# A change to a kernel

A Trainium2 kernel in raw Bass. Each change is traced through the code before it is run; then its result is given, and at the end why.

## The inputs

From the reference program:

~~~python
D_MODEL = 1024
BATCH = 1
SEQ = 256
DEPTH = 2
N_HEADS_MLA = 8
MLA_QK_NOPE = 64
MLA_QK_ROPE = 32
MLA_V = 64
MLA_Q_RANK = 768
MLA_KV_RANK = 256
MLA_QK = MLA_QK_NOPE + MLA_QK_ROPE
N_HEADS_SB = 8
SB_HEAD = 64
N_HEADS_MOBA = 8
MOBA_HEAD = 64
MOBA_BLOCK = 256
MOBA_TOPK = 3
MOBA_Q_CHUNK = 32
Q_BLOCK = 128
ROPE_THETA = 500000.0
PARTIAL_ROPE_DIM = MOBA_HEAD // 4
D_FF = 4 * D_MODEL
N_BRANCH = 3
EPS = 1e-6
NEG_INF = -1e30
W_MLA = N_HEADS_MLA * MLA_V
W_SB = N_HEADS_SB * SB_HEAD
W_MOBA = N_HEADS_MOBA * MOBA_HEAD
IN_SPLITS = (MLA_Q_RANK, MLA_KV_RANK, MLA_QK_ROPE, 3 * W_SB, 3 * W_MOBA, N_BRANCH * D_MODEL)
D_IN = sum(IN_SPLITS)
SPLIT_POINTS = [int(v) for v in np.cumsum(IN_SPLITS)[:-1]]
N_A_LAYERS = DEPTH // 2
N_B_LAYERS = DEPTH - N_A_LAYERS
N_DENSE = (DEPTH + 1) // 2
N_MOE = DEPTH // 2
ROPE_THETA_2 = 10000.0
LN_EPS = 1e-5
DN_ALPHA = (2.0 * DEPTH) ** 0.25
DN_BETA = (8.0 * DEPTH) ** -0.25
RET_HEADS = 4
RET_DK = D_MODEL // RET_HEADS
NSA_HEADS = 16
def setup_inputs(seed=0):
    out = dict(first_inputs(seed))
    for name, value in second_inputs(seed + 1).items():
        if name != "x":
            out[name + "_2"] = value
    return out
def setup_inputs(seed=0):
    import zlib
    import numpy as np
    out = dict(_drawn_inputs(seed))
    spreads = {}
    factors = {'norm1_g': 3.93,
     'q_norm_g': 8.0,
     'kv_norm_g': 8.0,
     'ret_gn_g_2': 17.796,
     'cmp_k_pe_2': 8.0,
     'cmp_k_w1_2': 2.858,
     'cmp_v_pe_2': 3.748}
    for name, (base, spread) in spreads.items():
        noise = np.random.default_rng([zlib.crc32(name.encode()), seed]).standard_normal(out[name].shape)
        drawn = base * np.exp(spread * noise) if base else spread * noise
        out[name] = __import__('jax').numpy.asarray(drawn.astype(out[name].dtype))
    for name, factor in factors.items():
        out[name] = (out[name] * factor).astype(out[name].dtype)
    return out
~~~

## The kernel

This version passes the check below. Parts that the changes do not touch are left out, as marked.

~~~python
from contextlib import ExitStack
import numpy as np
import concourse.bass as bass
from concourse import mybir
F32 = mybir.dt.float32
F32R = mybir.dt.float32r
BF16 = mybir.dt.bfloat16
I32 = mybir.dt.int32
ALU = mybir.AluOpType
ACT = mybir.ActivationFunctionType
AX = mybir.AxisListType.X
P = 128
S = 256
NT = S // P
D = 1024
DEPTH = 2
RING = 4
LEAD = 3
EXPERT_RING = 12
UROWS = 2
UCOLS = 512
USIZE = UROWS * UCOLS
KB = D // P
HD = 64
NH = 8
# ... lines 26 to 38 left out
D_FF2, N_EXP, D_FFE = 2816, 8, 3584
RELU2, SWIGLU, EXPERT = (512, 4, 1, 2), (256, 4, 2, 2), (512, 8, 1, 1)
# ... lines 41 to 46 left out
def modulation_schedule():
    chunks, after, own = [(0, "b", i * 512, i * 512) for i in range(4)], [-2] * FIRST_MODS, [True] * FIRST_MODS
    for l in range(DEPTH):
# ... lines 50 to 54 left out
        rest = [(l, "b", 2 * D + i * 512, 5 * D + i * 512) for i in range(2)]
        if l + 1 < DEPTH:
            rest += [(l + 1, "b", i * 512, i * 512) for i in range(4)]
        chunks += rest
# ... lines 59 to 73 stand in the diff
NSA_UNITS = [(name, int(i)) for name, i in (u.split(".") for u in (
    "kv0.0 kv0.1 kv0.2 kv0.3 q0.0 q0.1 q0.2 q0.3 q1.0 q1.1 v.0 q1.2 v.1 q1.3 v.2 kv1.0 v.3 kv1.1 k.0 kv1.2 k.1 kv1.3 k.2 "
    "gates.0 k.3 kv2.0 kv2.1 kv2.2 kv2.3").split())]
# ... lines 77 to 119 left out
class Counts:
    def __init__(self):
        self.n, self.loops = {}, []
        self.weave, self.pending = {}, None
    def at(self, name, more=0):
        v = self.n.get(name, 0) + more
        for reg, stride in self.loops:
            if stride.get(name):
                v = reg * stride[name] + v
        return v
    def add(self, name, k=1):
        self.n[name] = self.n.get(name, 0) + k
    def slot(self, ahead=0):
        k = self.n.get("unit", 0) + ahead
        v = k // RING
        for reg, stride in self.loops:
            assert stride.get("unit", 0) % RING == 0
            if stride.get("unit"):
                v = reg * (stride["unit"] // RING) + v
# ... lines 139 to 145 stand in the diff
        for reg, stride in self.loops:
            assert stride.get("unit", 0) % size == 0
# ... lines 148 to 153 stand in the diff
        unit = self.n["unit"] - 1
        pieces = self.weave.pop(unit, []) if not self.loops else []
        if self.pending is not None:
# ... lines 157 to 167 left out
SILENT = Silent()
def loop(e, c, n, body):
    before, loops = dict(c.n), c.loops
    c.loops = []
    body(SILENT, 0)
    stride = {k: v - before.get(k, 0) for k, v in c.n.items() if v != before.get(k, 0)}
    c.n, c.loops = dict(before), loops
# ... lines 175 to 183 left out
def program(nc, a, consts, decays, out):
    ctx = ExitStack()
    with ctx:
        def sb(name, shape, dt=F32):
            return ctx.enter_context(nc.sbuf_tensor(name, shape, dt))
        def sem(name):
            return ctx.enter_context(nc.semaphore(name))
        raw = sb("raw", [P, RING, USIZE])
        whi = sb("whi", [P, RING, USIZE], F32R)
        wlo = sb("wlo", [P, RING, USIZE], F32R)
# ... lines 194 to 216 left out
        ps = ctx.enter_context(nc.psum_tensor("ps", [P, 8, 512], F32))
        with ExitStack() as attentions:
            proj = attentions.enter_context(nc.sbuf_tensor("proj", [P, NT, 2560], F32))
            qT = attentions.enter_context(nc.sbuf_tensor("qT", [P, NH, S], F32))
# ... lines 221 to 226 stand in the diff
        onehotT = [sb(f"onehotT{b}", [P, S], F32R) for b in range(2)]
        spare = sb("spare", [P, 3, USIZE])
        eh, el = (sb(f"out_{part}", [P, D], F32R)[:, :] for part in ("hi", "lo"))
        router_h, router_l = (sb(f"router_{part}", [P, KB, N_EXP], F32R)[:, :, :] for part in ("hi", "lo"))
        def k_(name):
            return const[:, CONST_AT[name][0]:CONST_AT[name][1]]
        ident = k_("ident")
        raw_ready = [sem(f"raw_ready{i}") for i in range(RING)]
# ... lines 235 to 240 stand in the diff
        evac_dve = sem("evac_dve")
        t_ready = sem("t_ready")
        t_hi = sem("t_hi")
# ... lines 244 to 279 left out
        expert_raw = ([raw[:, (FIRST_EXPERT_RAW + i) % RING, :] for i in range(RING)] + [mod_b[:, i * USIZE:(i + 1) * USIZE] for i in range(3)]
# ... lines 281 to 332 left out
        NSA_GROUPS = [(s, kind, t, h0, n) for s in range(2) for kind in range(2) for t, h0, n in HEAD_GROUPS]
# ... lines 334 to 340 left out
        now = [route[:, 80:86], route[:, 86:92]]
        cmp_a = route[:, 128:256].rearrange("p (t e f) -> p t e f", t=NT, e=N_EXP)
        cmp_b = route[:, 256:384].rearrange("p (t e f) -> p t e f", t=NT, e=N_EXP)
# ... lines 344 to 349 stand in the diff
            def clear(e):
                e.wait_ge(t_lo, c.at("t", 2))
                e.wait_ge(job_act, c.at("job_a", 1))
# ... lines 353 to 359 left out
            def unit(e, lhs, tiles, k0, banks, width, first, last, blocks=UROWS, at=0):
                slot, _ = c.slot()
                e.wait_ge(split_hi, c.at("unit", 1))
# ... lines 363 to 368 left out
                e.wait_ge(split_lo, c.at("unit", RING + 1))
                for t in range(tiles):
                    for j in range(blocks):
                        w = slice(j * USIZE // blocks, j * USIZE // blocks + width)
                        mm = e.matmul(ps[0:lhs[2], banks[t], at:at + width], lhs[0][:, k0 + j, t * P:t * P + lhs[2]],
                                      wlo[:, slot, w], start=False, stop=last and j == blocks - 1)
                mm.then_inc(unit_used, 1)
                c.add("unit")
                for piece in c.passed():
# ... lines 378 to 393 stand in the diff
                for t in range(NT):
                    for i, (k0, banks, width, first, last, blocks, at) in enumerate(group):
                        for piece in between.get((t, i), ()):
# ... lines 397 to 402 left out
                        mm.then_inc(unit_used, 1)
# ... lines 404 to 407 left out
                def piece(e):
                    source(e)
                    for b in range(0, KB, 4):
                        bank = 6 + c.parity("t")
                        e.wait_ge(t_lo, c.at("t", 1))
                        for j in range(4):
                            tr = e.transpose(ps[:, bank, j * P:(j + 1) * P], src(t, b + j), ident)
                        tr.then_inc(t_ready, 1)
                        c.add("t")
# ... lines 417 to 478 left out
                def piece(e):
                    for h in range(first, first + 2 * n, 2):
                        def fill(e, bank):
                            for j in range(2):
                                for t in range(NT):
                                    tr = e.transpose(ps[0:d, bank, (j * NT + t) * P:(j * NT + t + 1) * P],
                                                     src[:, t, at + (h + j) * d:at + (h + j + 1) * d], ident)
                            return tr
                        side_job(e, fill)
# ... lines 488 to 527 left out
            def side_outputs(v, paired):
                def piece(e):
# ... lines 530 to 533 left out
                    for g, (t, h0, n) in enumerate(HEAD_GROUPS):
                        places = bank_order(n) if paired else list(range(n))
# ... lines 536 to 708 left out
            def column_unit(e, lhs, k0, region, first, last, blocks):
                slot, _ = c.slot()
                width = USIZE // blocks
# ... lines 712 to 736 left out
            def step_in(e, lhs, kind, part, pieces={}):
                wide, _, _, tiles = kind
# ... lines 739 to 745 left out
            def step_out(e, hid, kind, last=False, half=0):
                wide, _, _, tiles = kind
# ... lines 748 to 784 left out
            def mlp(e, src, lhs, hid, width, kind):
                wide, _, pair, tiles = kind
                steps = width // wide
# ... lines 788 to 800 left out
                else:
                    def body(e, i):
                        for half in range(pair):
                            step(e, lhs, hid, kind, half=half)
# ... lines 805 to 811 left out
                def at(w, *pieces):
                    c.weave.setdefault(base + SIDE + w, []).extend(pieces)
                def lat_turns(first):
                    def piece(e):
                        if first == 0:
                            source(e)
                        side_turn(e, lambda t, b: lat[:, t, (first + b) * P:(first + b + 1) * P], 4)
# ... lines 819 to 826 left out
                    def piece(e):
                        source(e)
                        side_turn(e, lambda t, b: work[:, t, (4 * half + b) * P:(4 * half + b + 1) * P], 4)
# ... lines 830 to 906 left out
                def at(i, *pieces):
                    c.weave.setdefault(i, []).extend(pieces)
# ... lines 909 to 979 left out
                def at(i, *pieces):
                    c.weave.setdefault(base + i, []).extend(pieces)
# ... lines 982 to 1056 left out
            def experts(e):
# ... lines 1058 to 1093 left out
                def gather(b):
# ... lines 1095 to 1103 left out
                    def rows(t):
                        return lambda e: job(e, lambda e, bank: e.transpose(ps[:, bank, 0:P],
                                                                            onehot[b][:, t, :].bitcast(F32), ident))
                    return [columns(half, part) for half in range(2) for part in (xth, xtl)] + [rows(t) for t in range(NT)]
                def scatter(b):
                    def part(t, n):
# ... lines 1110 to 1121 left out
                def one_expert(e, b, last=False):
                    now_, next_ = (tuple(gathered[b]) + (P,), tuple(gathered[1 - b]) + (P,))
                    hid = tuple(hidden_e) + (P,)
                    before = {4 + i: [piece] for i, piece in enumerate(scatter(1 - b))}
# ... lines 1126 to 1187 left out
                layer(pe, l)
            retention(pe)
            swiglu_dense(pe)
# ... lines 1191 to 1197 stand in the diff
                if c.expert_slot(ahead):
# ... lines 1199 to 1205 stand in the diff
                    split(e, LEAD)
                    c.add("unit")
                    for piece in c.passed():
# ... lines 1209 to 1211 left out
            def chunk(e, rows, read=None, pieces={}):
# ... lines 1213 to 1219 left out
                e.wait_ge(unit_used, c.at("unit", RING))
                read(e, 2 * side).then_inc(evac_act, 1)
            def side_chunk(e, rows, read=None, pieces={}):
# ... lines 1223 to 1226 left out
                def evacuate(e):
# ... lines 1228 to 1230 left out
                    e.wait_ge(unit_used, through)
# ... lines 1232 to 1240 left out
            def turn(e, hi, blocks, tiles=NT, by_tile=()):
                if by_tile:
                    for t, b in ((t, b) for t in by_tile for b in range(0, blocks, 4)):
# ... lines 1244 to 1246 left out
                        e.activation(hi[:, b:b + 4, t * P:(t + 1) * P], ps[:, bank, :].rearrange("p (b s) -> p b s", b=4),
                                     ACT.Copy).then_inc(t_hi, 1)
                    return
                for b in range(0, blocks, 2):
# ... lines 1251 to 1253 left out
                    e.activation(hi[:, b:b + 2, :].rearrange("p b s -> p (b s)"), ps[:, bank, 0:2 * tiles * P],
                                 ACT.Copy).then_inc(t_hi, 1)
# ... lines 1256 to 1331 left out
                def piece(e):
                    c.add("score")
                    vec(e)
                    for place_ in range(n):
                        at, span = t * NH + h0, slice(place_ * w, (place_ + 1) * w)
                        ex = e.activation(side_p[g % 2][:, span], scores_at[:, span], ACT.Exp, scale=scale,
                                          bias=nmax[:, at + place_:at + place_ + 1],
                                          accum_out=rsum[:, at + place_:at + place_ + 1])
                    ex.then_inc(exp_ready, 1)
                return piece
            def heads_rounded(first):
                def piece(e):
                    c.add("pv")
                    e.wait_ge(pv_ready, c.at("pv"))
                    e.activation(yh[:, first:first + 4, :], heads_at, ACT.Copy).then_inc(head_hi, 1)
# ... lines 1347 to 1362 left out
                def piece(e):
                    c.add("score")
                    vec(e)
                    e.activation(stick_p[g], stick_lb, ACT.Exp).then_inc(prob_ready, 1)
# ... lines 1367 to 1399 left out
            def activate_columns(e, kind):
# ... lines 1401 to 1403 left out
                e.wait_ge(unit_used, c.at("unit", RING))
                e.activation(act_tmp[:, 0, :], ps[:, 0, :], ACT.Silu).then_inc(evac_act, 1)
            def hidden_rounded(e, hi, kind, half):
                n = kind[0] // P
                e.wait_ge(evac_dve, c.at("chunk", 2))
                e.activation(hi[:, half * n:half * n + n, :], hidden_columns[:, 0:n, :], ACT.Copy).then_inc(part_hi, 1)
# ... lines 1410 to 1420 left out
            def activate(e, kind, bank=0):
                wide, tiles = kind[0], kind[3]
                e.wait_ge(unit_used, c.at("unit", RING))
# ... lines 1424 to 1434 left out
            def mlp(e, hi, width, kind, end):
                steps, pair = width // kind[0], kind[2]
# ... lines 1437 to 1440 left out
                if kind is RELU2:
                    for s in range(2, steps):
                        column_step(e, hi, kind, s % 2)
                else:
                    def body(e, i):
# ... lines 1446 to 1452 stand in the diff
                def at(w, *pieces):
                    c.weave.setdefault(base + SIDE + w, []).extend(pieces)
                def lat_squares(first, width, at_):
# ... lines 1456 to 1469 left out
                def keys(t):
                    def piece(e):
                        if t == 0:
                            e.drain()
                            e.wait_ge(evac_dve, c.at("chunk", 2))
                        dst = k_cat[:, t, :].rearrange("p (h d) -> p h d", h=NH)[:, :, 0:HD]
                        src = proj[:, t, 0:1024].rearrange("p (h d) -> p h d", h=NH)[:, :, 0:HD]
                        e.activation(dst, src, ACT.Copy).then_inc(key_ready, 1)
# ... lines 1478 to 1532 left out
                def at(i, *pieces):
                    c.weave.setdefault(i, []).extend(pieces)
# ... lines 1535 to 1559 left out
            def sparse_attention(e):
                base = c.n.get("unit", 0)
                def at(i, *pieces):
                    c.weave.setdefault(base + i, []).extend(pieces)
                def twice_values(e):
                    e.drain()
                    e.wait_ge(evac_dve, c.at("chunk", 2))
                    for t in range(NT):
                        src = proj[:, t, 256:512].rearrange("p (g r d) -> p g r d", g=NSA_G, r=1)
                        e.activation(work[:, t, 512:1024].rearrange("p (g r d) -> p g r d", g=NSA_G, r=2),
                                     src.broadcast_to([P, NSA_G, 2, HD]), ACT.Copy).then_inc(key_ready, 1)
                def rounded(w):
                    def piece(e):
                        vec(e)
                        e.activation(flat_h[w], flat[w], ACT.Copy).then_inc(act_ready, 1)
                    return piece
                def gelu(w):
                    def piece(e):
                        e.wait_ge(unit_used, c.at("unit", RING - 1))
                        e.activation(cmp_hid[w], ps[0:CW, 4 + w, 0:CMP_HID], ACT.Gelu_apprx_tanh).then_inc(hid_ready, 1)
# ... lines 1580 to 1601 left out
                for name, i in NSA_UNITS:
# ... lines 1603 to 1608 left out
                    def evacuate(e, side=side, at_=at_, through=through):
                        e.wait_ge(unit_used, through)
# ... lines 1611 to 1625 left out
            def experts(e):
                turn_second(e)
                e.activation(xth, x[:, :, :], ACT.Copy).then_inc(act_ready, 1)
# ... lines 1629 to 1636 left out
                def output(e):
                    e.wait_ge(unit_used, c.at("unit", RING))
                    for n in range(2):
                        e.activation(eh[:, n * 512:(n + 1) * 512], ps[:, 2 + n, :], ACT.Copy).then_inc(out_hi, 1)
# ... lines 1641 to 1714 left out
        def cmp_jobs(plain):
            return ([plain(cmp_pT[s], lambda bank: ps[0:CH, bank, 0:S]) for s in range(2)]
                    + [plain(work[:, t, s * 512:(s + 1) * 512], lambda bank: ps[:, bank, :])
# ... lines 1718 to 1729 stand in the diff
            def add_modulation(e, m):
                n, total = m // 4, mod_sum[:, m // 4 % 2, :]
                if MOD_OWN[m]:
                    w = ada_raw[:, :].rearrange("p (j n) -> p j n", j=UROWS)
                    e.wait_ge(ada_ready, OWN_MODS.index(m) * 16 + 16)
                else:
                    r = RAW_OF_MOD[m]
                    w = raw[:, r % RING, :].rearrange("p (j n) -> p j n", j=UROWS)
                    e.wait_ge(raw_ready[r % RING], r // RING * 16 + 16)
# ... lines 1739 to 1748 left out
            def take_modulation(e):
                n = c.n.get("mod", 0)
                l, name, to, _ = MOD_CHUNKS[n]
                buf = {"a": mod_a, "b": mod_b}[name]
                e.wait_ge(bias_ready[2 * (name == "b") + (to >= 2 * D)], 16 * (l + 1))
                e.wait_ge(mod_summed, n + 1)
                e.tensor_tensor(buf[:, to:to + 512], ps[:, 7, :], buf[:, to:to + 512], ALU.add).then_inc(job_dve, 1)
# ... lines 1756 to 1764 left out
            def chunk(e, rows, read=None, pieces=()):
# ... lines 1766 to 1772 left out
                e.wait_ge(unit_used, c.at("unit", RING))
                read(e, 2 * side).then_inc(evac_dve, 1)
            def side_chunk(e, rows, read=None, pieces={}):
# ... lines 1776 to 1779 left out
                def evacuate(e):
# ... lines 1781 to 1783 left out
                    e.wait_ge(unit_used, through)
# ... lines 1785 to 1788 left out
            def turn(e, hi, lo, blocks, tiles=NT, by_tile=()):
                if by_tile:
                    for t, b in ((t, b) for t in by_tile for b in range(0, blocks, 4)):
# ... lines 1792 to 1795 left out
                        e.tensor_tensor(lo[w], ps[:, bank, :].rearrange("p (b s) -> p b s", b=4),
                                        hi[w].bitcast(F32), ALU.subtract).then_inc(t_lo, 1)
                    return
                for b in range(0, blocks, 2):
# ... lines 1800 to 1802 left out
                    e.tensor_tensor(lo[:, b:b + 2, :].rearrange("p b s -> p (b s)"), ps[:, bank, 0:2 * tiles * P],
                                    hi[:, b:b + 2, :].rearrange("p b s -> p (b s)").bitcast(F32),
                                    ALU.subtract).then_inc(t_lo, 1)
# ... lines 1806 to 1863 left out
            def rope_heads(e, src, heads, half, cos, sin, at, scratch=att):
                shape = [P, heads, half]
# ... lines 1866 to 1880 left out
                def piece(e):
                    c.add("score")
                    e.wait_ge(score_ready, c.at("score"))
                    top = nmax[:, t * NH + h0:t * NH + h0 + n]
                    e.tensor_reduce(top, scores_at.rearrange("p (h k) -> p h k", h=n), AX, ALU.max)
                    e.drain()
                    e.tensor_scalar(top, top, -scale, None, ALU.mult)
                    to_act(e)
# ... lines 1889 to 1895 left out
                def piece(e):
                    c.add("exp")
                    e.wait_ge(exp_ready, c.at("exp"))
                    r = rsum[:, t * NH + h0:t * NH + h0 + n]
                    e.reciprocal(r, r)
                    e.drain()
                    p = side_p[g % 2].rearrange("p (h k) -> p h k", h=n)
                    e.tensor_tensor(p, p, over_heads(r, n, w), ALU.mult).then_inc(prob_ready, 1)
                return piece
            def heads_remainder(first):
                def piece(e):
                    c.add("pv")
                    c.add("head")
                    e.wait_ge(head_hi, c.at("head"))
                    e.tensor_tensor(yl[:, first:first + 4, :], heads_at, yh[:, first:first + 4, :].bitcast(F32),
                                    ALU.subtract).then_inc(head_lo, 1)
# ... lines 1912 to 1918 left out
                def piece(e):
                    c.add("score")
                    e.wait_ge(score_ready, c.at("score"))
                    from_act(e)
                    e.tensor_copy(stick_lb, scores_at)
                return piece
            def stick_logs(g):
                def piece(e):
                    e.drain()
                    from_act(e)
                    e.scalar_tensor_tensor(stick_keep[g], stick_lb, 0.0, stick_p[g], ALU.max, ALU.add)
                    to_pe(e)
                return piece
            def stick_add(g):
                def piece(e):
                    c.add("score")
                    e.wait_ge(score_ready, c.at("score"))
                    e.tensor_tensor(stick_lb, stick_lb, scores_at, ALU.add)
                    to_act(e)
# ... lines 1938 to 1953 left out
            def hidden_remainder(e, hid, kind, half):
# ... lines 1955 to 1957 left out
                e.wait_ge(part_hi, c.at("part"))
                e.tensor_tensor(hid[1][:, w, :], hidden_columns[:, 0:n, :], hid[0][:, w, :].bitcast(F32),
                                ALU.subtract).then_inc(part_lo, 1)
# ... lines 1961 to 1979 left out
            def mlp(e, hid, width, kind, end):
                steps, pair = width // kind[0], kind[2]
# ... lines 1982 to 1987 left out
                        column_step(e, hid, kind, s % 2)
                else:
                    def body(e, i):
# ... lines 1991 to 1997 stand in the diff
                def at(w, *pieces):
                    c.weave.setdefault(base + SIDE + w, []).extend(pieces)
                def lat_written(e):
# ... lines 2001 to 2016 left out
                    def piece(e):
                        rope_heads(e, proj[:, t, 1024:1056].rearrange("p (h d) -> p h d", h=1), 1, 16,
                                   cos_mla[:, t, :], sin_mla[:, t, :], 4608)
                        kt = k_cat[:, t, :].rearrange("p (h d) -> p h d", h=NH)
                        e.tensor_copy(kt[:, :, HD:MLA_QK], row_over_heads(proj[:, t, 1024:1056], NH))
                    return piece
                def rope_tiles(src, heads, half, cos, sin):
                    shape, n = [P, NT, heads, half], NT * heads * half
# ... lines 2025 to 2290 left out
                    def piece(e):
                        if t == 0 and h == 0:
                            chunks_read_by_act(e)
                        at = base + h * RET_DK
                        rope_heads(e, proj[:, t, at:at + RET_DK].rearrange("p (h d) -> p h d", h=1), 1, P,
                                   k_("ret_cos")[:, t * P:(t + 1) * P], k_("ret_sin")[:, t * P:(t + 1) * P], 0)
# ... lines 2297 to 2301 left out
                def at(i, *pieces):
                    c.weave.setdefault(i, []).extend(pieces)
# ... lines 2304 to 2336 left out
                    def piece(e):
                        chunks_read_by_act(e)
                        for t in range(NT):
                            i = h * NT + t
                            e.scalar_tensor_tensor(view(t, h), view(t, h), st[:, 16 + i:17 + i], ret_V[:, t, h * 512:(h + 1) * 512],
                                                   ALU.mult, ALU.mult)
                        if h:
                            to_pe(e)
# ... lines 2345 to 2387 left out
            def sparse_attention(e):
                base = c.n.get("unit", 0)
                def at(i, *pieces):
                    c.weave.setdefault(base + i, []).extend(pieces)
                def rope_heads_of_tiles(first, wait=False, tell=False):
                    def piece(e):
# ... lines 2394 to 2396 left out
                        shape = [P, NT, 4, 32]
# ... lines 2398 to 2406 left out
                    def piece(e):
                        for t in range(NT):
                            src = proj[:, t, first:first + 256].rearrange("p (g r d) -> p g r d", g=NSA_G, r=1)
                            e.tensor_copy(dst[:, t, 0:512].rearrange("p (g r d) -> p g r d", g=NSA_G, r=2),
                                          src.broadcast_to([P, NSA_G, 2, HD]))
                        to_pe(e)
# ... lines 2413 to 2431 left out
                    def piece(e):
                        from_act(e)
                        e.tensor_tensor(flat_l[w], flat[w], flat_h[w].bitcast(F32), ALU.subtract)
                        to_pe(e)
# ... lines 2436 to 2528 left out
            def own_attention(e, key_rope, key_twice_):
# ... lines 2530 to 2539 left out
                def output(i):
                    s, kind, t, _, _ = NSA_GROUPS[i]
# ... lines 2542 to 2553 left out
                    dst = work[:, t, s * 512:(s + 1) * 512].rearrange("p (h d) -> p h d", h=NH)
# ... lines 2555 to 2575 left out
            def experts(e):
# ... lines 2577 to 2646 left out
                def add_output(b):
                    def part(t, n):
                        def piece(e):
                            c.add("comb")
                            e.wait_ge(comb_ready, c.at("comb"))
                            w = slice(n * 512, (n + 1) * 512)
                            e.scalar_tensor_tensor(x[:, t, w], ps[:, 4 + t, :], now[b][:, 4 + t:5 + t], x[:, t, w],
                                                   ALU.mult, ALU.add).then_inc(comb_free, 1)
# ... lines 2655 to 2789 left out
            sparse_attention(dve)
            experts(dve)
            last_layer_norm(dve)
# ... lines 2793 to 2808 stand in the diff
                    for m in mods_after(unit):
                        if not MOD_OWN[m]:
                            load_modulation(e, m)
                    for m in mods_after(unit - 1):
                        if MOD_OWN[m]:
                            load_own_modulation(e, m)
            def buffer_free(e, r):
                before = r - RING
# ... lines 2817 to 2823 stand in the diff
            def load_own_modulation(e, m):
                i = OWN_MODS.index(m)
                if i:
                    e.wait_ge(mod_used, OWN_MODS[i - 1] + 1)
                e.dma_start(ada_raw[:, :], ada_rows(m)).then_inc(ada_ready, 16)
            def load_modulation(e, m):
                r = RAW_OF_MOD[m]
                buffer_free(e, r)
                e.dma_start(raw[:, r % RING, :], ada_rows(m)).then_inc(raw_ready[r % RING], 16)
            def load_expert(e, src, first=False):
                at, _ = c.expert_slot()
                e.wait_ge(split_lo, c.at("unit", 1 if first else 1 + RING - EXPERT_RING))
                e.dma_start(expert_raw[at], src).then_inc(expert_ready[at], 16)
                c.add("unit")
            def rows(w, at, blocks=UROWS):
                return w[bass.ds(at, blocks * P), :].rearrange("(j p) n -> p j n", p=P)
            def tile(w, column, group, groups=4):
                return w[bass.ds((column * groups + group) * P, P), :]
            def columns(e, w, n_rows, first, width):
                for i in range(units_of(n_rows)):
                    load(e, rows(w, i * UROWS * P)[:, :, bass.ds(first, width)])
# ... lines 2845 to 2850 stand in the diff
                        load(e, tile(w_in, s + u // 2 * steps, u % 2, 2))
                    elif kind is EXPERT:
                        load_expert(e, tile(w_in, s + u // 4 * steps, u % 4), first)
# ... lines 2854 to 2861 left out
            def mlp(e, w_in, w_out, width, kind):
                steps, pair = width // kind[0], kind[2]
                mlp_in(e, w_in, steps, kind, 0)
                def body(e, i):
# ... lines 2866 to 2872 stand in the diff
                    mlp_in(e, w_in, steps, kind, s + 1)
                    mlp_out(e, w_out, steps, kind, s)
                mlp_out(e, w_out, steps, kind, steps - 1, by_columns=True)
# ... lines 2876 to 2900 left out
            def experts(e):
# ... lines 2902 to 2906 left out
                def one_expert(e, i):
                    def body(e, s):
                        mlp_in(e, w_in[i], D_FFE // 512, EXPERT, s + 1)
                        mlp_out(e, w_out[i], D_FFE // 512, EXPERT, s)
# ... lines 2911 to 2913 left out
                def one_round(e, r):
                    mlp_in(e, w_in[0], D_FFE // 512, EXPERT, 0, range(LEAD, 8))
                    loop(e, c, N_EXP - 1, one_expert)
                    def body(e, s):
                        mlp_in(e, w_in[N_EXP - 1], D_FFE // 512, EXPERT, s + 1)
                        mlp_out(e, w_out[N_EXP - 1], D_FFE // 512, EXPERT, s)
# ... lines 2920 to 2923 left out
            sp.dma_start(const[:, 0:NFIRST], consts[:, 0:NFIRST]).then_inc(const_ready, 16)
# ... lines 2925 to 2928 left out
            for i, m in enumerate(FIRST_LOADS):
                sp.dma_start(first_raw[m], ada_rows(m)).then_inc(first_ready[m], 16)
                if i == 7:
                    sp.dma_start(x[:, :, :], a["x"].rearrange("o (t p) n -> p (o t) n", p=P)).then_inc(x_ready, 16)
# ... lines 2933 to 2941 stand in the diff
            for name, i in NSA_UNITS:
                if name == "gates":
                    load(sp, rows(a["nsa_w_gates"], 0, KB))
# ... lines 2945 to 2947 left out
                    load(sp, tile(a["nsa_w_kv_2"], NSA_COLUMNS[name] // 512, i))
# ... lines 2949 to 2954 left out
            sp.wait_ge(x_done, 1)
            sp.dma_start(rows_out[:, 0, :], x[:, 0, :]).then_inc(stored, 16)
            for h in range(2):
                sp.wait_ge(x_done, 2 + h)
                sp.dma_start(rows_out[:, 1, h * 512:(h + 1) * 512], x[:, 1, h * 512:(h + 1) * 512]).then_inc(stored, 16)
            sp.wait_ge(stored, 48)
        def pool_program(pool, c):
            def broadcast(v, n):
                return v.rearrange("(o n) -> o n", o=1).broadcast_to([P, n])
            def after(e, used, name):
                c.add(name)
                e.wait_ge(used, c.at(name))
# ... lines 2967 to 2972 left out
            def load_bias(e, l, region):
                buf, at, to = ((mod_a[:, 0:2 * D], 3 * D, 5 * D), (mod_a[:, 2 * D:3 * D], 2 * D, 3 * D),
                               (mod_b[:, 0:2 * D], 0, 2 * D), (mod_b[:, 2 * D:3 * D], 5 * D, 6 * D))[region]
                after(e, bias_used[region], f"bias{region}")
                e.dma_start(buf, broadcast(a["b_ada"][l][at:to], to - at)).then_inc(bias_ready[region], 16)
# ... lines 2978 to 3024 left out
        def _(pool):
            pool_program(pool, Counts())
        @block.sync
        def _(sp):
            sp_program(sp, Counts())
        @block.tensor
        def _(pe):
            pe_program(pe, Counts())
        @block.scalar
        def _(act):
            act_program(act, Counts())
        @block.vector
        def _(dve):
# ... lines 3038 to 3073 left out
~~~

## The check

Each version is built for the chip and then run in the instruction-level simulator with its race detector on. The run must end, and the outputs must be finite and agree with the reference within bounds. A version can fail by a data race, a semaphore race, a deadlock, NaN or inf, wrong values, a read of memory that it has not written, or a refusal by the build. The simulator fills memory that was never written with NaN and refuses most reads of bytes that still belong to an earlier tile. The race detector takes semaphore waits and drains, with what follows from them, as order. Queue order serves between TensorE's matmuls and transposes, except in the row-tile case below; on another engine it does not order a compute instruction's write after an earlier compute instruction's read, whatever the distance. It also counts as data races, when nothing orders them, two engines on one PSUM bank and 32-partition quadrant, reads included; two matmuls from different row tiles of one tiling mode into one bank and quadrant; and two Pool instructions in which different Q7 cores both read or both write the same 16 partitions, the cores being counted from each operand's start partition. A wait on an engine's compute instruction covers its earlier compute instructions. Most reads of SBUF or PSUM bytes last written under another tensor's name are refused, padding included.

## Change 1, to the kernel above

~~~diff
--- before.py
+++ after.py
@@ -59,15 +59,26 @@
         after += [base + ATT_UNITS + 8 * n + 6 + 2 * i for n in range(len(rest)) for i in range(4)]
         own += [False] * (4 * len(rest))
     return chunks, after, own
+SEAMS = [(88, 81, 75, (78, 80, 81, 83), (79, 80, 82, 83)),
+         (152, 130, 92, (134, 136, 138, 140), (135, 137, 139, 141)),
+         (240, 233, 227, (230, 232, 233, 235), (231, 232, 234, 235)),
+         (304, 282, 244, (286, 288, 290, 292), (287, 289, 291, 293)),
+         (368, 352, 336, (362, 362, 363, 363), (363, 363, 364, 364)),
+         (434, 420, 372, (422, 424, 426, 428), (423, 425, 427, 429))]
+NARROW_SEAM = 1
+SEAM_UNITS = [first + i for first, *_ in SEAMS for i in range(4)]
+def seams_before(unit):
+    return sum(u < unit for u in SEAM_UNITS)
 MOD_CHUNKS, MOD_AFTER, MOD_OWN = modulation_schedule()
 RAW_MODS = [m for m, own in enumerate(MOD_OWN) if not own]
 OWN_MODS = [m for m, own in enumerate(MOD_OWN) if own and m >= FIRST_MODS]
-RAW_OF_MOD = {m: MOD_AFTER[m] + 1 + i for i, m in enumerate(RAW_MODS)}
+RAW_OF_MOD = {m: MOD_AFTER[m] + 1 + i - seams_before(MOD_AFTER[m] + 1) for i, m in enumerate(RAW_MODS)}
 MOD_OF_RAW = {r: m for m, r in RAW_OF_MOD.items()}
 FIRST_EXPERT_UNIT = 471
-FIRST_EXPERT_RAW = FIRST_EXPERT_UNIT + len(RAW_MODS)
+FIRST_EXPERT_RAW = FIRST_EXPERT_UNIT + len(RAW_MODS) - len(SEAM_UNITS)
 def mods_through(unit):
     return sum(MOD_AFTER[m] <= unit for m in RAW_MODS)
+UNIT_OF_RAW = {u + mods_through(u - 1) - seams_before(u): u for u in range(FIRST_EXPERT_UNIT) if u not in SEAM_UNITS}
 def mods_after(unit):
     return [m for m, after in enumerate(MOD_AFTER) if after == unit]
 HEAD_GROUPS = [(0, 0, NH), (1, 0, NH // 2), (1, NH // 2, NH // 2)]
@@ -139,7 +150,7 @@
         return k % RING, v
     def raw_slot(self, ahead=0, size=RING, first=0):
         d = self.n.get("unit", 0) + ahead
-        k = d + mods_through(d - 1) - first
+        k = d + mods_through(d - 1) - seams_before(d) - first
         if k < 0:
             return None
         v = k // size
@@ -148,6 +159,11 @@
             if stride.get("unit"):
                 v = reg * (stride["unit"] // size) + v
         return k % size, v
+    def seam(self, ahead=0):
+        unit = self.n.get("unit", 0) + ahead
+        return SEAM_UNITS.index(unit) if unit in SEAM_UNITS and not self.loops else None
+    def follows_seam(self, ahead):
+        return self.n.get("unit", 0) + ahead - RING in SEAM_UNITS and not self.loops
     def expert_slot(self, ahead=0):
         return self.raw_slot(ahead, EXPERT_RING, FIRST_EXPERT_RAW)
     def passed(self):
@@ -221,6 +237,13 @@
             kT = attentions.enter_context(nc.sbuf_tensor("kT", [P, NH, S], F32))
             mod_sum = attentions.enter_context(nc.sbuf_tensor("mod_sum", [P, 2, 512], F32))
             ada_raw = attentions.enter_context(nc.sbuf_tensor("ada_raw", [P, USIZE], F32))
+        with ExitStack() as seams:
+            seam_hi = seams.enter_context(nc.sbuf_tensor("seam_hi", [P, 4, USIZE], F32R))
+            seams.enter_context(nc.sbuf_tensor("seam_gap", [P, USIZE], F32))
+            seam_lo = seams.enter_context(nc.sbuf_tensor("seam_lo", [P, 4, USIZE], F32R))
+        with ExitStack() as seams:
+            seams.enter_context(nc.sbuf_tensor("seam_below", [P, 5, USIZE], F32))
+            seam_in = seams.enter_context(nc.sbuf_tensor("seam_in", [P, 4, USIZE], F32))
         gathered = [[sb(f"gathered_{part}{b}", [P, KB, P], F32R) for part in ("hi", "lo")] for b in range(2)]
         hidden_e = [sb(f"hidden_{part}", [P, 4, P], F32R) for part in ("hi", "lo")]
         onehot = [sb(f"onehot{b}", [P, NT, P], F32R) for b in range(2)]
@@ -235,6 +258,8 @@
         expert_ready = [sem(f"expert_ready{i}") for i in range(EXPERT_RING)]
         split_hi = sem("split_hi")
         split_lo = sem("split_lo")
+        seam_raw = [sem(f"seam_raw{i}") for i in range(4)]
+        seam_rounded, seam_split = sem("seam_rounded"), sem("seam_split")
         unit_used = sem("unit_used")
         tile_used = sem("tile_used")
         evac_act = sem("evac_act")
@@ -344,6 +369,9 @@
         rt = route[:, 384:512]
         def bank_order(n):
             return [h for odd in range(2) for h in range(odd, n, 2)]
+        def seam_part(buf, i):
+            used = 352 if i // 4 == NARROW_SEAM else UCOLS
+            return buf[:, i % 4, :].rearrange("p (j n) -> p j n", j=UROWS)[:, :, 0:used]
         def units_of(k_rows):
             return k_rows // (UROWS * P)
         def pe_program(pe, c):
@@ -378,16 +406,24 @@
                     piece(e)
             def half_unit(e, lhs, t, ahead, k0, bank, width, first, last, blocks=UROWS, at=0):
                 slot, _ = c.slot(ahead)
-                e.wait_ge(split_hi, c.at("unit", ahead + 1))
+                hi, lo, seam = whi[:, slot, :], wlo[:, slot, :], c.seam(ahead)
+                if seam is None:
+                    e.wait_ge(split_hi, c.at("unit", ahead + 1))
+                else:
+                    hi, lo = seam_hi[:, seam % 4, :], seam_lo[:, seam % 4, :]
+                    e.wait_ge(seam_rounded, seam + 1)
                 for j in range(blocks):
                     w = slice(j * USIZE // blocks, j * USIZE // blocks + width)
                     for part in lhs[:2]:
-                        e.matmul(ps[:, bank, at:at + width], part[:, k0 + j, t * P:(t + 1) * P], whi[:, slot, w],
+                        e.matmul(ps[:, bank, at:at + width], part[:, k0 + j, t * P:(t + 1) * P], hi[:, w],
                                  start=first and j == 0 and part is lhs[0], stop=False)
-                e.wait_ge(split_lo, c.at("unit", ahead + RING + 1))
+                if seam is None:
+                    e.wait_ge(split_lo, c.at("unit", ahead + RING + 1))
+                else:
+                    e.wait_ge(seam_split, seam + 1)
                 for j in range(blocks):
                     w = slice(j * USIZE // blocks, j * USIZE // blocks + width)
-                    mm = e.matmul(ps[:, bank, at:at + width], lhs[0][:, k0 + j, t * P:(t + 1) * P], wlo[:, slot, w],
+                    mm = e.matmul(ps[:, bank, at:at + width], lhs[0][:, k0 + j, t * P:(t + 1) * P], lo[:, w],
                                   start=False, stop=last and j == blocks - 1)
                 return mm
             def by_tile(e, lhs, group, between={}, tell=False):
@@ -1191,7 +1227,18 @@
             sparse_attention(pe)
             experts(pe)
         def act_program(act, c):
+            def split_seam(i):
+                def piece(e):
+                    e.wait_ge(seam_raw[i % 4], 16 * (i // 4) + 16)
+                    e.activation(seam_part(seam_hi, i), seam_part(seam_in, i), ACT.Copy).then_inc(seam_rounded, 1)
+                return piece
+            for k, (_, _, _, places, _) in enumerate(SEAMS):
+                for i, unit in enumerate(places):
+                    c.weave.setdefault(unit, []).append(split_seam(4 * k + i))
             def split(e, ahead):
+                if c.seam(ahead) is not None:
+                    e.drain().then_inc(split_hi, 1)
+                    return
                 slot, _ = c.slot(ahead)
                 at, turn_ = c.raw_slot(ahead)
                 src, ready = raw[:, at, :], raw_ready[at]
@@ -1199,7 +1246,7 @@
                     at, turn_ = c.expert_slot(ahead)
                     src, ready = expert_raw[at], expert_ready[at]
                 e.wait_ge(ready, turn_ * 16 + 16)
-                e.wait_ge(unit_used, c.at("unit", ahead + 1))
+                e.wait_ge(unit_used, c.at("unit", ahead + 1 - (RING if c.follows_seam(ahead) else 0)))
                 e.activation(whi[:, slot, :], src, ACT.Copy).then_inc(split_hi, 1)
             def pass_units(e, n, pieces={}, first=0):
                 for i in range(n):
@@ -1446,7 +1493,8 @@
                         for half in (1, 0):
                             column_step(e, hi, kind, half)
                     column_step(e, hi, kind, 0)
-                    loop(e, c, (steps - 3) // pair, body)
+                    loop(e, c, (steps - 3) // pair - 1, body)
+                    body(e, 0)
                 end(e)
             def layer(e, l):
                 base = c.n.get("unit", 0)
@@ -1718,12 +1766,24 @@
                        for s in range(2) for t in range(NT)])
         vec_ready_last, last_root = sem("vec_ready_last"), sem("last_root")
         def dve_program(dve, c):
+            def split_seam(i):
+                def piece(e):
+                    e.wait_ge(seam_rounded, i + 1)
+                    e.tensor_tensor(seam_part(seam_lo, i), seam_part(seam_in, i), seam_part(seam_hi, i).bitcast(F32),
+                                    ALU.subtract).then_inc(seam_split, 1)
+                return piece
+            for k, (_, _, _, _, places) in enumerate(SEAMS):
+                for i, unit in enumerate(places):
+                    c.weave.setdefault(unit, []).append(split_seam(4 * k + i))
             def split(e, ahead):
-                slot, _ = c.slot(ahead)
-                src = expert_raw[c.expert_slot(ahead)[0]] if c.expert_slot(ahead) else raw[:, c.raw_slot(ahead)[0], :]
-                e.wait_ge(split_hi, c.at("unit", ahead + 1))
-                e.tensor_tensor(wlo[:, slot, :], src, whi[:, slot, :].bitcast(F32),
-                                ALU.subtract).then_inc(split_lo, 1)
+                if c.seam(ahead) is not None:
+                    e.drain().then_inc(split_lo, 1)
+                else:
+                    slot, _ = c.slot(ahead)
+                    src = expert_raw[c.expert_slot(ahead)[0]] if c.expert_slot(ahead) else raw[:, c.raw_slot(ahead)[0], :]
+                    e.wait_ge(split_hi, c.at("unit", ahead + 1))
+                    e.tensor_tensor(wlo[:, slot, :], src, whi[:, slot, :].bitcast(F32),
+                                    ALU.subtract).then_inc(split_lo, 1)
                 if not c.loops and e is not SILENT:
                     for m in mods_after(c.n.get("unit", 0) + ahead):
                         add_modulation(e, m)
@@ -1991,7 +2051,8 @@
                         for half in (1, 0):
                             column_step(e, hid, kind, half)
                     column_step(e, hid, kind, 0)
-                    loop(e, c, (steps - 3) // pair, body)
+                    loop(e, c, (steps - 3) // pair - 1, body)
+                    body(e, 0)
                 end(e)
             def layer(e, l):
                 base = c.n.get("unit", 0)
@@ -2793,16 +2854,28 @@
         extra_used, rounds_ready = sem("extra_used"), sem("rounds_ready")
         last_gain, x_done = sem("last_gain"), sem("x_done")
         def sp_program(sp, c):
+            def load_seam(e, k, free, sources):
+                e.wait_ge(unit_used, free + RING)
+                for i, src in enumerate(sources):
+                    dst = seam_in[:, i, :]
+                    if len(src.shape) == 3:
+                        dst = dst.rearrange("p (j n) -> p j n", j=src.shape[1])[:, :, 0:src.shape[2]]
+                    e.dma_start(dst, src).then_inc(seam_raw[i], 16)
             def load(e, src):
-                slot, _ = c.raw_slot()
-                if c.loops:
-                    e.wait_ge(split_lo, c.at("unit", 1))
-                else:
-                    buffer_free(e, c.n.get("unit", 0) + mods_through(c.n.get("unit", 0) - 1))
-                dst = raw[:, slot, :]
-                if len(src.shape) == 3:
-                    dst = dst.rearrange("p (j n) -> p j n", j=src.shape[1])[:, :, 0:src.shape[2]]
-                e.dma_start(dst, src).then_inc(raw_ready[slot], 16)
+                for k, (_, trigger, free, _, _) in enumerate(SEAMS):
+                    if c.n.get("unit", 0) == trigger and not c.loops and e is not SILENT:
+                        load_seam(e, k, free, seam_sources(k))
+                if c.seam() is None:
+                    slot, _ = c.raw_slot()
+                    if c.loops:
+                        e.wait_ge(split_lo, c.at("unit", 1))
+                    else:
+                        unit = c.n.get("unit", 0)
+                        buffer_free(e, unit + mods_through(unit - 1) - seams_before(unit))
+                    dst = raw[:, slot, :]
+                    if len(src.shape) == 3:
+                        dst = dst.rearrange("p (j n) -> p j n", j=src.shape[1])[:, :, 0:src.shape[2]]
+                    e.dma_start(dst, src).then_inc(raw_ready[slot], 16)
                 c.add("unit")
                 if not c.loops and e is not SILENT:
                     unit = c.n["unit"] - 1
@@ -2817,7 +2890,7 @@
                 if before in MOD_OF_RAW:
                     e.wait_ge(mod_used, MOD_OF_RAW[before] + 1)
                 elif before >= 0:
-                    e.wait_ge(split_lo, before - sum(o < before for o in MOD_OF_RAW) + 1 + RING)
+                    e.wait_ge(split_lo, UNIT_OF_RAW[before] + 1 + RING)
             def ada_rows(m):
                 l, _, _, first = MOD_CHUNKS[m // 4]
                 return tile(a["w_ada"][l], first // 512, m % 4)
@@ -2845,6 +2918,16 @@
             def tiled(e, w, n_rows, column):
                 for i in range(units_of(n_rows)):
                     load(e, tile(w, column, i, units_of(n_rows)))
+            def seam_sources(k):
+                if k in (0, 2):
+                    return [tile(a["w_ff1"][k // 2], 0, i) for i in range(4)]
+                if k == 1:
+                    return [rows(a["w_in_narrow"][1], i * UROWS * P)[:, :, bass.ds(0, 352)] for i in range(units_of(D))]
+                if k == 3:
+                    return [tile(a["ret_w_in_2"][0], 0, i) for i in range(4)]
+                if k == 4:
+                    return [tile(a["ffn_w_in_2"][0], u // 2 * (D_FF2 // SWIGLU[0]), u % 2, 2) for u in range(4)]
+                return [tile(a["nsa_w_kv_2"], 0, i) for i in range(4)]
             def mlp_in(e, w_in, steps, kind, s, units=range(8), first=False):
                 for u in units:
                     if kind is SWIGLU and u < 4:
@@ -2866,7 +2949,7 @@
                     for k in range(pair):
                         mlp_in(e, w_in, steps, kind, i * pair + (k + 1))
                         mlp_out(e, w_out, steps, kind, i * pair + k)
-                looped = 0 if kind is RELU2 else (steps - 1) // pair
+                looped = 0 if kind is RELU2 else (steps - 1) // pair - 1
                 if looped:
                     loop(e, c, looped, body)
                 for s in range(looped * pair, steps - 1):
@@ -2933,9 +3016,8 @@
             sp.wait_ge(raw_cleared, 1)
             for l in range(DEPTH):
                 layer(sp, l)
-            for part in range(3):
-                loop(sp, c, 2, lambda e, i: [tiled(e, a["ret_w_in_2"][0], D, i * 2 + (part * 4 + side))
-                                             for side in range(2)])
+            for side in range(12):
+                tiled(sp, a["ret_w_in_2"][0], D, side)
             for kg, n in RET_OUT + [(kg, n) for n in range(2) for kg in (6, 7)]:
                 load(sp, tile(a["ret_w_out_2"][0], n, kg, 8))
             mlp(sp, a["ffn_w_in_2"][0], a["ffn_w_out_2"][0], D_FF2, SWIGLU)
~~~

### Trace

1. Hunks in order.
- Tables: `SEAMS`, `SEAM_UNITS` (24 units) and `seams_before`; `RAW_OF_MOD`, `FIRST_EXPERT_RAW` and `UNIT_OF_RAW` renumber raw loads.
- `Counts`: `raw_slot` subtracts seams; new `seam` and `follows_seam`.
- SBUF: `seam_hi`, `seam_gap`, `seam_lo`, then `seam_below`, `seam_in`, each stack closed at once.
- Semaphores: `seam_raw[4]`, `seam_rounded`, `seam_split`. `seam_part` cuts 352 or 512 columns.
- PE `half_unit`: takes seam buffers and waits.
- ACT: woven `split_seam`; `split` drains for a seam; the `unit_used` wait is relaxed after a seam; one swiglu trip is unrolled.
- DVE: the same but for the `unit_used` wait, with subtraction and `split_lo`.
- SP: `load_seam`, `load`, `buffer_free`, `seam_sources`, `looped` reduced by one, retention loop unrolled.

2. Addresses. `attentions` closes before the seam tensors, so they start at its base. `proj` is 2·2560·4 = 20480 B, `qT` and `kT` 8192 B each, `mod_sum` and `ada_raw` 4096 B each: 45056 B. `seam_hi` is 0..16383, the gap ends at 20480, and `seam_lo` is 20480..36863. `seam_below` is 20480 B, so `seam_in` is also 20480..36863. Thus `seam_hi` lies in `proj`, and `seam_in` equals `seam_lo` and covers `qT` plus `kT`. `mod_sum` and `ada_raw` start at 36864 and are untouched. There is no growth in space.

3. Is `seam_in` = `seam_lo` harmful? DVE computes `seam_lo = seam_in - seam_hi` with the same `seam_part` pattern on both, element onto its own element. The Trainium skill gives `tensor_tensor` no 2-port mode, so no second half runs ahead. PE reads the bytes as `seam_lo`, last written as `seam_lo`. The next `seam_in` is written by DMA before it is read. Exact overlap closes.

4. Raw numbering. Unit u has raw index u + mods through u-1 − seams before u. A chunk after unit a has a+1+i − seams before a+1, which is the next number. The sequence stays dense, so `raw_ready[r % RING]` with `r // RING * 16 + 16` still counts each slot's loads. `FIRST_EXPERT_RAW` falls by 24, a multiple of 4, so `expert_raw` keeps its raw slots; unit 471 gives expert index 0. `UNIT_OF_RAW[before] + 1 + RING` is the `split_lo` value after that unit is split. Closed.

5. Unit map. The MLPs run 88..151 and 240..303 (8 steps, 8 units each). Retention has 48+16 units, 304..367. Swiglu has 11·6 = 66, 368..433. NSA has 29 listed units from 434. The first fields 88, 152, 240, 304, 368 and 434 are the phase starts.

6. Sources. k=0,2: `tile(w_ff1, 0, i)`; k=1: 352 columns in four row blocks; k=4: `u // 2 * 11, u % 2, 2`, the same as `mlp_in` with s=0. Retention's old order part·4 + i·2 + side runs 0..11, as `range(12)` does. k=5 uses column 0 where the old code uses `NSA_COLUMNS["kv0"] // 512`; that table is left out. The narrow load writes 352 of 512, and ACT and DVE touch exactly these, so no padding is read by them. The width in PE's narrow call is left out.

7. Deadlock at the trigger? `unit_used` carries an offset of 4: evacuation waits `c.at("unit", RING)`. At 81 SP waits 75+4, meaning units 0..74 finished; units through 80 are already loaded, so PE can reach that. ACT's piece at unit 78 follows `split(e, LEAD)` of unit 81, whose load comes after `load_seam`. Middle case: at 282 SP waits for 248, long past. Last: at 420 it waits for 376. ACT at 422 has split 425, loaded after 420. DVE pieces sit at or after their ACT partners' units. No cycle is visible.

8. Counts per seam. Piece 4k+i waits `seam_raw[i]` ≥ 16k+16, `seam_rounded` rises to 4k+i+1, and PE waits `seam + 1`. Equal places 362,362,363,363 append in order. The DMAs of seam k+1 wait for a `free` at or past the end of seam k's units (92 after 88..91, 156 < 227, 244, 308 < 336, 372), so PE has read `seam_lo` and `seam_hi`. ACT's next `seam_hi` write follows through `seam_raw`. Closed.

9. `split_hi` and `split_lo` for a seam come from `e.drain().then_inc`. The Trainium skill names a drain's increment as a real completion signal, so totals stay one per unit from one engine.

10. Is the relaxed wait enough? For unit 92, `unit_used` ≥ 92+1−4 = 89, so units 0..84 are done. Slot 0 was last used by 84, because 88 read seam buffers. DVE's `wlo` write follows via `split_hi`. Sound, provided PE reads units 88..91 only through `half_unit`; `unit` and `column_unit` know no seam. `step_in` and the callers are left out; `by_tile` is the natural path for a phase's first group, but that is not printed.

11. Loops. Swiglu on SP: `looped` = 5−1 = 4 trips of 12 units, 372..419; 420..431 run plain, so trigger 420 is seen. ACT and DVE: steps−3 = 8, four bodies, three looped and one plain. A body of two steps is 12 units; if column step s starts at 372+6(s−1), the last body has 420..431, covering places 422..429. Stride 12 divides by 4. In SP's loop, unit 372 waits `split_lo` ≥ 373, units through 368 split; its raw predecessor is 364. Closed. The SILENT trip pops weave entries only of a loop's first body, 384..395 here, which holds no seam place.

12. Aliased lifetimes. The DMA over `qT`/`kT` waits on PE's count, and PE completes matmuls in order, so PE readers before unit 75 (or 227, 336) are covered; earlier writers fed those reads. Later writes of `proj` by evacuations wait `unit_used` after the group, so they follow the seam matmuls. One question remains: `by_tile(..., tell=...)` could release tile 0 while tile 1 still reads `seam_hi`. If that evacuation wrote `proj` it would race. The callers are left out; NSA's evacuation shows `wait_ge(unit_used, through)`, which covers whole units. The last reads of `proj` by DVE and ACT before 78, 230 and 362 are also left out.

13. Later tenants. `spare` starts at 16384+4096+2048+2048 = 24576 and ends at 36864, over `seam_in`. It is filled only by expert loads, slot 7 or later, after unit 471's splits, long past 437. Closed.

14. Legality. ACT writes F32R from F32, DVE subtracts through `.bitcast(F32)`, and both operands are in SBUF on partition 0. The DMAs go from SP without a cast. Six semaphores are added; the total cannot be formed.

15. Weighing. No printed line produces a fault. The riskiest access is ACT's `seam_hi` write over `proj`; against PE's units before `free` it is ordered by `unit_used` ≥ `free + RING`, then `seam_raw`. The remaining risk is a reader of `proj` or `qT` in unseen lines, which would be a data race. The forecast is a pass.

Verdict before the run: it passes the check (chance of passing: 75 in 100).

### Result

The version passed the check. It also gave the right result on a Trainium2 chip.

## Why change 1 passed

A near version read memory that it had not written, or went out of bounds:

~~~text
RuntimeError: Attempt to read data for sbuf tensor seam_in (id: 40) accessed memory that's potentially conflicting with
  - seam_lo (line 242, 
~~~

From that version to this one:

~~~diff
--- before.py
+++ after.py
@@ -66,4 +66,5 @@
          (368, 352, 336, (362, 362, 363, 363), (363, 363, 364, 364)),
          (434, 420, 372, (422, 424, 426, 428), (423, 425, 427, 429))]
+NARROW_SEAM = 1
 SEAM_UNITS = [first + i for first, *_ in SEAMS for i in range(4)]
 def seams_before(unit):
@@ -369,4 +370,7 @@
         def bank_order(n):
             return [h for odd in range(2) for h in range(odd, n, 2)]
+        def seam_part(buf, i):
+            used = 352 if i // 4 == NARROW_SEAM else UCOLS
+            return buf[:, i % 4, :].rearrange("p (j n) -> p j n", j=UROWS)[:, :, 0:used]
         def units_of(k_rows):
             return k_rows // (UROWS * P)
@@ -1227,5 +1231,5 @@
                 def piece(e):
                     e.wait_ge(seam_raw[i % 4], 16 * (i // 4) + 16)
-                    e.activation(seam_hi[:, i % 4, :], seam_in[:, i % 4, :], ACT.Copy).then_inc(seam_rounded, 1)
+                    e.activation(seam_part(seam_hi, i), seam_part(seam_in, i), ACT.Copy).then_inc(seam_rounded, 1)
                 return piece
             for k, (_, _, _, places, _) in enumerate(SEAMS):
@@ -1766,5 +1770,5 @@
                 def piece(e):
                     e.wait_ge(seam_rounded, i + 1)
-                    e.tensor_tensor(seam_lo[:, i % 4, :], seam_in[:, i % 4, :], seam_hi[:, i % 4, :].bitcast(F32),
+                    e.tensor_tensor(seam_part(seam_lo, i), seam_part(seam_in, i), seam_part(seam_hi, i).bitcast(F32),
                                     ALU.subtract).then_inc(seam_split, 1)
                 return piece
~~~

The narrowest place is shared memory: `seam_in` and `seam_lo` both start 20480 bytes above the common base. Seam 1, the narrow one, loads `bass.ds(0, 352)` columns, and `load_seam` writes only `[:, :, 0:src.shape[2]]` of each 512-column half. The other 160 columns of each half hold what seam 0's subtraction wrote as `seam_lo`, unless a left-out line rewrote them.

The near version read the whole `seam_in[:, i % 4, :]` on ACT and again on DVE. Its message, a read of `seam_in` conflicting with `seam_lo`, fits those columns; the reader is likely the ACT copy, which comes first. The message does not name the instruction.

Here `seam_part` gives `used = 352` when `i // 4 == NARROW_SEAM`, for source and destination alike, so every column read under `seam_in` was loaded under that name. The full-width seams load all 1024 elements. The deciding rule, refusal of bytes last written under another tensor's name, padding included, is the check's, and the message shows it. Whether the stale columns would alter a chip result is not run; PE's width for that group is left out.

The exact overlap is otherwise safe because DVE's subtraction waits for `seam_rounded`, overwrites each element in place, and the next load waits on `unit_used`.

The trace in hindsight. Step 6 decided it: "ACT and DVE touch exactly these, so no padding is read by them" is the point on which the near version failed, though the last step ranked `seam_hi` over `proj` as riskier. 

Recounted: 20480 for both seam tensors; units 0..84 done before unit 92's split; 12-unit bodies ending at 420..431.

Steps 5, 10, 11 and 12 rest on left-out lines (`RET_OUT`, callers of `half_unit`, opening MLP steps, readers of `proj`). Step 13's "slot 7 or later" rests on the left-out tail of `expert_raw`, and its "after unit 471's splits" is not shown: without `first`, the wait in `load_expert` for unit 478, slot 7, is `split_lo` ≥ 471, which covers units through 466, still past 437. The step also omits `gathered` over `seam_hi` and `onehot` over `seam_in`.

The pass settles, for the simulator, the doubts about `tell` and late `proj` readers; the separate chip run shows only a right result.

To carry over. When staging buffers share addresses under two names and one load is narrower than the slot, check that every read under the loaded name covers only the columns that load wrote, on each engine that reads it.
